# A change to a kernel

A Trainium2 kernel in raw Bass. Each change is traced through the code before it is run; then its result is given, and at the end why.

## The inputs

From the reference program:

~~~python
D_MODEL = 1024
BATCH = 1
SEQ = 128
DEPTH = 2
DEC_BATCH = 1
DEC_SEQ = 256
PAST_LEN = 128
GRID_W = 64
N_MIXERS = 2
N_LAYERS_A = (DEPTH + 1) // 2
N_LAYERS_B = DEPTH // 2
HD_A = 64
H_A = D_MODEL // (2 * HD_A)
H_B = 16
HD_B = D_MODEL // H_B
NA_KH = 8
NA_KW = 16
ROPE_BASE = 10000.0
N_GROUPS = 4
EXP_PER_GROUP = 8
N_EXPERTS = N_GROUPS * EXP_PER_GROUP
TOP_K = 2
D_EXPERT = 512
MOE_BLOCK = 128
Q_BLOCK = 128
LN_EPS = 1e-5
DEEPNORM_ALPHA = (2.0 * DEPTH) ** 0.25
DEEPNORM_BETA = (8.0 * DEPTH) ** -0.25
kernel_name = 'hybrid_diffattn_natten_hmoe_prefix_step'
_drawn_inputs = setup_inputs
def setup_inputs(seed: int = 0) -> dict:
    key = jax.random.key(seed)
    ks = jax.random.split(key, 26)
    f32 = jnp.float32
    D = D_MODEL
    def nrm(k, shape, scale):
        return jax.random.normal(k, shape, f32) * scale
    return {
        'x_prompt': nrm(ks[0], (BATCH, SEQ, D), 1.0),
        'x_sample': nrm(ks[1], (DEC_BATCH, DEC_SEQ, D), 1.0),
        'cache_a_k': nrm(ks[2], (DEC_BATCH, N_LAYERS_A, PAST_LEN, 2 * H_A, HD_A), 1.0),
        'cache_a_v': nrm(ks[3], (DEC_BATCH, N_LAYERS_A, PAST_LEN, H_A, 2 * HD_A), 1.0),
        'cache_b_k': nrm(ks[4], (DEC_BATCH, N_LAYERS_B, PAST_LEN, H_B, HD_B), 1.0),
        'cache_b_v': nrm(ks[5], (DEC_BATCH, N_LAYERS_B, PAST_LEN, H_B, HD_B), 1.0),
        'c': nrm(ks[6], (DEC_BATCH, D), 1.0),
        'c_ctx': nrm(ks[7], (D,), 1.0),
        'w_ada': nrm(ks[8], (DEPTH, D, 6 * D), 0.5 * D ** -0.5),
        'b_ada': nrm(ks[9], (DEPTH, 6 * D), 0.02),
        'ln_g': 1.0 + nrm(ks[10], (DEPTH, 2, D), 0.02),
        'ln_b': nrm(ks[11], (DEPTH, 2, D), 0.02),
        'w_qkv_a': nrm(ks[12], (N_LAYERS_A, D, 3 * D), D ** -0.5),
        'lam_a': nrm(ks[13], (N_LAYERS_A, 4, HD_A), 0.1),
        'subln_a': 1.0 + nrm(ks[14], (N_LAYERS_A, 2 * HD_A), 0.02),
        'w_o_a': nrm(ks[15], (N_LAYERS_A, D, D), DEEPNORM_BETA * D ** -0.5),
        'w_qkv_b': nrm(ks[16], (N_LAYERS_B, D, 3 * D), D ** -0.5),
        'rpb_b': nrm(ks[17], (N_LAYERS_B, H_B, 2 * NA_KH - 1, 2 * NA_KW - 1), 0.02),
        'w_o_b': nrm(ks[18], (N_LAYERS_B, D, D), DEEPNORM_BETA * D ** -0.5),
        'w_rg': nrm(ks[19], (DEPTH, D, N_GROUPS), D ** -0.5),
        'b_rg': nrm(ks[20], (DEPTH, N_GROUPS), 0.01),
        'w_re': nrm(ks[21], (DEPTH, D, N_EXPERTS), D ** -0.5),
        'b_re': nrm(ks[22], (DEPTH, N_EXPERTS), 0.01),
        'w_gate': nrm(ks[23], (DEPTH, N_EXPERTS, D, D_EXPERT), D ** -0.5),
        'w_up': nrm(ks[24], (DEPTH, N_EXPERTS, D, D_EXPERT), D ** -0.5),
        'w_down': nrm(ks[25], (DEPTH, N_EXPERTS, D_EXPERT, D), DEEPNORM_BETA * D_EXPERT ** -0.5),
    }
def setup_inputs(seed=0):
    import zlib
    import numpy as np
    out = dict(_drawn_inputs(seed))
    spreads = {}
    factors = {'cache_b_k': 6.238,
     'cache_b_v': 5.197,
     'lam_a': 8.0,
     'subln_a': 31.501,
     'rpb_b': 200.0,
     'b_rg': 54.463,
     'b_re': 64.0}
    for name, (base, spread) in spreads.items():
        noise = np.random.default_rng([zlib.crc32(name.encode()), seed]).standard_normal(out[name].shape)
        drawn = base * np.exp(spread * noise) if base else spread * noise
        out[name] = jnp.asarray(drawn.astype(out[name].dtype))
    for name, factor in factors.items():
        out[name] = (out[name] * factor).astype(out[name].dtype)
    return out
~~~

## The kernel

This version passes the check below. Parts that the changes do not touch are left out, as marked.

~~~python
from contextlib import ExitStack
import math
import numpy as np
import concourse.bass as bass
from concourse import mybir
P = 128
D = 1024
KD = D // P
NT = 3
LAYERS = 2
HEADS = 16
HD = 64
PAIRS = HEADS // 2
NE = 32
NG = 4
EPG = NE // NG
DE = 512
TOPK = 2
G = 4
BLK = P // G
FW = DE // G
W = 2 * FW
WD = D // G
NB = (NT * P * TOPK + NE * (BLK - 1)) // BLK
NBX = NB + 2
RING = 6
HALVES = 2
GU, DN = 4, 2
POOL_CHUNKS = (3, 5)
CH = 2048
GRID_W = 64
NA_KH, NA_KW = 8, 16
ROWS = 256 // GRID_W
BM = 6
SCALE = HD ** -0.5
# ... lines 36 to 42 left out
I32 = mybir.dt.int32
ACT = mybir.ActivationFunctionType
# ... lines 45 to 52 stand in the diff
T_NACT = T_CUM + N_CUM
T_NBLK, T_LAST, T_ODD, T_EVEN, T_N = (T_NACT + i for i in range(1, 6))
def constants():
# ... lines 56 to 73 left out
    start = np.clip(q - NA_KW // 2, 0, GRID_W - NA_KW)
    c[:, C_WIN:C_WIN + GRID_W] = np.where((k >= start) & (k < start + NA_KW), 0.0, -BIG)
# ... lines 76 to 81 stand in the diff
                    w_rg, b_rg, w_re, b_re, w_gate, w_up, w_down, consts,
                    y_prompt, y_sample, new_a_k, new_a_v, new_b_k, new_b_v):
    ctx = ExitStack()
    with ctx:
        def sb(name, shape, dt=F32):
            return ctx.enter_context(nc.sbuf_tensor(name, shape, dt))
        def overlay(tensors):
            with ExitStack() as s:
                return [s.enter_context(nc.sbuf_tensor(n, shape, dt)) for n, shape, dt in tensors]
        def sem(name):
            return ctx.enter_context(nc.semaphore(name))
        def sem2(name):
            return [sem(f"{name}_{l}") for l in range(LAYERS)]
        cst = sb("cst", [P, C_ZERO])
        x = sb("x", [P, NT, D])
        modb = sb("modb", [P, 4, D])
# ... lines 98 to 104 stand in the diff
        negm = sb("negm", [P, 2, 2])
        sums = sb("sums", [P, 2, 2])
        rsum = sb("rsum", [P, 2 * HEADS])
        st = sb("st", [P, 2, 6])
        mv = sb("mv", [P, NT, 2])
# ... lines 110 to 116 stand in the diff
        idy = sb("idy", [P, 1], I32)
        toki = sb("toki", [P, NBX], I32)
        idx = sb("idx", [P, 1], I32)
        tabi = sb("tabi", [1, T_N], I32)
# ... lines 121 to 137 stand in the diff
        prob = [hTf[:, 768 * (1 + i):768 * (2 + i)].rearrange("p (h n) -> p h n", h=2) for i in range(2)]
        probT = hTf[:, 2304:3072].rearrange("p (h n) -> p h n", h=2)
# ... lines 140 to 144 left out
        ps_t = ctx.enter_context(nc.psum_tensor("ps", [P, 8 * 512], F32))
        ps = ps_t[:, :].rearrange("p (b n) -> p b n", b=8)
        def tile_ps(t):
            return ps_t[:, 1024 * t:1024 * (t + 1)]
        ident = cst[:, C_ID:C_ID + P]
        ones = cst[:, C_ONE:C_ONE + P]
        tri = cst[:, C_TRI:C_TRI + P]
        mdram = nc.dram_tensor("mdram", (LAYERS, 2, 6 * D), F32).ap()
        xmod = nc.dram_tensor("xmod", (NT * P, D), F32).ap()
# ... lines 154 to 167 stand in the diff
        pad_zero, pad_done = sem("pad_zero"), sem("pad_done")
        hank_ld, flip_done, flip_used = sem("hank_ld"), sem("flip_done"), sem("flip_used")
        out_done = sem("out_done")
        ctx_ld = sem2("ctx_ld")
        h_rdy, hT_ps, hT_rdy = sem2("h_rdy"), sem2("hT_ps"), sem2("hT_rdy")
        qkv_done, qkv_ev = sem2("qkv_done"), sem2("qkv_ev")
        roped = sem("roped")
# ... lines 175 to 181 left out
        moe_land = [[sem(f"moe_land{l}_{i}") for i in range(RING)] for l in range(LAYERS)]
        gu_used, dn_used = sem2("gu_used"), sem2("dn_used")
        idx_rdy, idy_rdy, gath = sem2("idx_rdy"), sem2("idy_rdy"), sem2("gath")
        xs_rdy, hp_rdy, ht_done, sg_rdy, hm_rdy = sem2("xs_rdy"), sem2("hp_rdy"), sem2("ht_done"), sem2("sg_rdy"), sem2("hm_rdy")
# ... lines 186 to 203 stand in the diff
            return eng.value_load(tabi[0:1, bass.ds(col, 1)] if not isinstance(col, int) else tabi[0:1, col:col + 1],
                                  min_val=lo, max_val=hi)
        def wait_apart(eng, step, s, value):
            eng.wait_ge(s, value)
            eng.sem_inc(step, 1)
        def taken(l, s, start):
            return (gu_used[l], start * 2 + (s // 2 + 1)) if s < GU else (dn_used[l], start * 2 + (s - GU + 1))
        def read_up(b):
            return b * 2 + 4
# ... lines 213 to 256 stand in the diff
                    n = WO0[l] + cidx
                    sp.wait_ge(st_free, n + 1)
                    sp.dma_start(raw[:, n % RING, 0:nk * D].rearrange("p (k n) -> p k n", k=nk),
# ... lines 260 to 266 stand in the diff
                odd = table(sp, T_ODD, 0, 1)
                if HALVES == 2:
                    sp.wait_ge(xmod_w[l], 16)
                    sp.wait_ge(out_done, 32 * (l + 1))
                def load(i):
                    at = odd + i
                    e = table(sp, T_LIST + at, 0, NE - 1)
                    base = (at % HALVES) * RING
                    freed = table(sp, T_CUM + 2 - HALVES + at, 0, NB)
                    for s in range(RING):
                        if isinstance(i, int):
                            sp.wait_ge(st_free, MOE0[l] + s + 1)
                        else:
                            sp.wait_ge(*taken(l, s, freed))
                            sp.wait_ge(moe_land[l][s], i * 16 + 16)
                        dst = ring[:, bass.ds(base + s, 1), :]
                        if s < GU:
                            src = (w_gate, w_up)[s % 2][l, bass.ds(e, 1)]
                            src = src.rearrange("a (p k) n -> p (a k) n", k=KD)[:, 4 * (s // 2):4 * (s // 2) + 4, :]
                            dst = dst.rearrange("p a (k n) -> p (a k) n", k=4)
                        else:
                            src = w_down[l, bass.ds(e, 1)]
                            src = src.rearrange("a (c m p) n -> p (a c) m n", c=2, m=2)[:, s - GU, :, :]
                            dst = dst.rearrange("p a (m n) -> p (a m) n", m=2)
                        sp.dma_start(dst, src).then_inc(moe_land[l][s], 16)
# ... lines 292 to 299 stand in the diff
                pool.dma_start(bpad[hf], consts[0:HEADS * BM, C_ZERO:C_ZERO + P]).then_inc(pad_zero, 16)
            pool.wait_ge(pad_zero, 32)
# ... lines 302 to 304 left out
            def rows(l, cnd, vec):
                return mdram[l, cnd:cnd + 1, vec * D:(vec + 1) * D].to_broadcast([P, D])
            def load_mod(l, stage):
                for cnd in range(2):
                    for i, vec in enumerate((3 * stage + 1, 3 * stage)):
                        pool.dma_start(modb[:, 2 * cnd + i, :], rows(l, cnd, vec)).then_inc(mod_ld, 16)
            def load_ln(l, stage):
                for cnd in range(2):
# ... lines 313 to 322 stand in the diff
                pool.dma_start(vctx[:, :], cv[0, 0].rearrange("t h d -> t (h d)")).then_inc(ctx_ld[l], 16)
                if l == 1:
                    for r in range(2):
                        if r:
                            pool.wait_ge(flip_done, 6)
                        for hf in range(2):
                            src = bass.AP(tensor=bpad.tensor, offset=(hf * HEADS * BM + r * 8 * BM) * P,
# ... lines 330 to 333 left out
                            pool.dma_start(hank[64 * hf:64 * hf + 64, :].rearrange("p (a n) -> p a n", n=GRID_W),
                                           src).then_inc(hank_ld, 16)
                nk, nv = ((new_a_k, new_a_v), (new_b_k, new_b_v))[l]
                pool.wait_ge(qkv_ev[l], 6)
# ... lines 338 to 347 stand in the diff
                pool.wait_ge(xm_rdy[l], NT)
                pool.dma_start(xmod.rearrange("(t p) d -> p t d", p=P), qkv[:, :, 0:D]).then_inc(xmod_w[l], 16)
                pool.wait_ge(tok_rdy[l], 1)
                pool.wait_ge(tab_rdy[l], 1)
                n_blk = table(pool, T_NBLK, 24, NB)
# ... lines 353 to 362 left out
                def store(b):
# ... lines 364 to 367 left out
                    pool.indirect_dma_start(out=ybuf.rearrange("r (j w) -> (r j) w", j=G),
                                            out_offset=bass.IndirectOffsetOnAxis(ap=idy[:, 0:1], axis=0),
                                            in_=yo[:, :], in_offset=None).then_inc(y_wr[l], 16)
                def next_gather(b):
                    pool.wait_ge(xs_rdy[l], b + 1)
                    gather(b + 1)
# ... lines 374 to 382 stand in the diff
                with pool.Fori(1, n_blk) as b:
                    next_gather(b + 1)
                    store(b)
                wait_apart(pool, pool_steps, gath[l], n_blk * 16 + 32)
                wait_apart(pool, pool_steps, y_wr[l], n_blk * 16)
# ... lines 388 to 392 left out
            for t in range(NT):
                pool.wait_ge(x_rdy[1], t + 1)
                dst = y_prompt[0] if t == 0 else y_sample[0, (t - 1) * P:t * P, :]
                pool.dma_start(dst, x[:, t, :]).then_inc(out_done, 16)
            pool.wait_ge(out_done, 16 * (4 + NT))
        @block.scalar
        def _(act):
            small = 0
            def load(dst, src):
                nonlocal small
                act.dma_start(dst, src).then_inc(ld_small, 16)
                small += 16
# ... lines 405 to 425 stand in the diff
                for t in range(NT):
# ... lines 427 to 448 stand in the diff
                def exps(u):
                    t = u // PAIRS
# ... lines 451 to 455 left out
                    for h in range(2):
                        src = ps[:, 2 * (u % 2) + h, 0:n] if l == 0 else s_sb[:, h, 0:n]
                        ins = act.activation(e[:, h, 0:n], src, ACT.Exp, bias=negm[:, u % 2, h:h + 1],
                                             scale=SCALE if l == 0 else 1.0, accum_out=sums[:, u % 2, h:h + 1])
                    ins.then_inc(exp_done[l], 1)
                def take_pT(u):
# ... lines 462 to 467 left out
                    else:
                        act.activation(probT[:, :, 0:n], ps[:, 4:6, 0:n], ACT.Copy).then_inc(pT_ev[l], 1)
                def take_o(u):
                    if l == 0 and u % PAIRS == PAIRS - 1:
                        act.wait_ge(pv_done[l], u + 1)
                        act.activation(o[:, u // PAIRS, :], tile_ps(3), ACT.Copy).then_inc(o_ev[l], 1)
                exps(0)
                exps(1)
                for u in range(UNITS):
                    take_pT(u)
                    if u + 2 < UNITS:
                        exps(u + 2)
# ... lines 480 to 490 stand in the diff
                act.wait_ge(tab_rdy[l], 1)
                n_blk = table(act, T_NBLK, 24, NB)
                def body(b):
                    act.wait_ge(gu_used[l], read_up(b))
                    act.activation(sg[:, :], ps[:, 1, 0:FW], ACT.Silu).then_inc(sg_rdy[l], 1)
# ... lines 496 to 509 stand in the diff
            pe.sem_inc(st_free, RING)
            for l in range(LAYERS):
                pe.sem_inc(gu_used[l], 2)
                pe.sem_inc(dn_used[l], 2)
# ... lines 514 to 544 stand in the diff
                return a[:, k * P:(k + 1) * P]
            def transpose_tiles(src, ready, done, rows=by_stride):
                for t in range(NT):
                    pe.wait_ge(ready, t + 1)
                    for k in range(KD):
                        ins = nc.tensor.transpose(tile_ps(t)[:, k * P:(k + 1) * P], rows(src(t), k), ident)
                    ins.then_inc(done, 1)
            def project(lhs, nk, k0, slot, last, tile_done):
                for kk in range(nk):
                    k = k0 + kk
                    for t in range(NT):
                        for hf in range(2):
                            ins = mm(ps[:, 2 * t + hf, :], lhs[:, k, t * P:(t + 1) * P],
                                     raw[:, slot, kk * D + hf * 512:kk * D + (hf + 1) * 512],
                                     start=(k == 0), stop=(k == KD - 1))
# ... lines 560 to 575 stand in the diff
                            f = 6 * g + i
                            if f >= 2:
                                pe.wait_ge(flip_used, f - 1)
                            mm(ps[:, 6 + f % 2, :], cst[:, C_FLIP:C_FLIP + P], hank[:, i * 512:(i + 1) * 512],
# ... lines 580 to 585 stand in the diff
                pe.wait_ge(ctx_ld[l], 32)
                for j in range(PAIRS):
# ... lines 588 to 591 left out
                    for t in range(NT):
                        ins = nc.tensor.transpose(ps[:, bq, t * P:(t + 1) * P], qkv[:, t, j * P:(j + 1) * P], ident)
                    ins.then_inc(qk_ps[l], 1)
# ... lines 595 to 648 left out
                for cidx, nk in enumerate(WO_K):
                    n = WO0[l] + cidx
                    wait_chunk(pe, n)
# ... lines 652 to 662 stand in the diff
                        ins = mm(ps[:, 6, t * w36:(t + 1) * w36], hT[:, k, t * P:(t + 1) * P], wr[:, l, k, :],
# ... lines 664 to 670 stand in the diff
                    for i in range(t + 1):
                        mm(ps[:, 7, t * NE:(t + 1) * NE], tri if i == t else ones, a_all[:, i, :],
                           start=(i == 0), stop=(i == t))
                for t in range(NT):
                    ins = mm(ps[0:NE, 5, 0:1], a_all[:, t, :], ones[:, 0:1], start=(t == 0), stop=(t == NT - 1))
                ins.then_inc(rt_pe[l], 1)
# ... lines 677 to 679 left out
                mm(ps[:, 3, 0:NE], rt[0:NE, 640:768], tri[0:NE, 0:NE], start=True, stop=True).then_inc(rt_pe[l], 1)
# ... lines 681 to 708 left out
                def transpose_h(b):
                    pe.wait_ge(hp_rdy[l], b + 1)
                    nc.tensor.transpose(ps[:, 3, 0:P], hp[:, :], ident).then_inc(ht_done[l], 1)
                def down(b, slot, landed):
                    pe.wait_ge(hm_rdy[l], b + 1)
                    pe.wait_ge(yo_rdy[l], b + 1)
                    for c in range(2):
                        pe.wait_ge(moe_land[l][GU + c], landed)
                        for q in range(2):
                            for j in range(G):
                                ins = mm(ps[j * BLK:(j + 1) * BLK, 5, 0:WD], hm[:, 2 * c + q, :],
# ... lines 720 to 728 stand in the diff
                        landed = (at + even) * 16 + 16
                        first = table(pe, T_CUM + 1 + at, 0, NB)
                        end = table(pe, T_CUM + 2 + at, 1, NB)
                        with pe.Fori(first, end) as b:
# ... lines 733 to 758 stand in the diff
            chain(v.tensor_scalar(subg[:, :], subg[:, :], 1.0 - LAM_INIT, None, ALU.mult))
# ... lines 760 to 773 stand in the diff
                chain(v.tensor_scalar(ri, ri, -1.0, float(0x5F3759DF), ALU.mult, ALU.add))
# ... lines 775 to 778 left out
            def rsqrt(r, a, tmp):
                guess(r, a)
                for _ in range(3):
# ... lines 782 to 788 stand in the diff
                    chain(v.scalar_tensor_tensor(modb[:, sc, :], modb[:, sc, :], 1.0, lnb[:, 2, :], ALU.add, ALU.mult))
            def layer_norm(l, stage, src, ready):
                dve.wait_ge(lnb_ld, 64 * (2 * l + stage + 1))
                for t in range(NT):
# ... lines 793 to 796 left out
                    dve.drain()
# ... lines 798 to 800 left out
                for t in range(NT):
                    chain(v.tensor_scalar(x[:, t, :], x[:, t, :], mv[:, t, 0:1], rstd[:, t:t + 1], ALU.subtract, ALU.mult))
                    if ready is not None:
# ... lines 804 to 810 left out
                        else:
                            chain(v.tensor_tensor(qkv[:, t, 0:D], x[:, t, :], modb[:, sc, :], ALU.mult))
                            v.tensor_tensor(qkv[:, t, 0:D], qkv[:, t, 0:D], modb[:, sc + 1, :], ALU.add).then_inc(ready, 1)
                        if stage == 0:
                            dve.drain()
                if ready is not None:
                    dve.drain()
                    dve.sem_inc(mod_used, 1)
                for t in range(NT):
                    chain(v.tensor_tensor(x[:, t, :], x[:, t, :], lnb[:, 2, :], ALU.mult))
                    chain(v.tensor_tensor(x[:, t, :], x[:, t, :], lnb[:, 3, :], ALU.add))
                    if stage == 1:
# ... lines 823 to 831 stand in the diff
                            hv = qkv[:, t, g * D:(g + 1) * D].rearrange("p (h a b j) -> p h a b j", a=2, b=2, j=16)\
# ... lines 833 to 844 left out
                            v.tensor_tensor(x1, tmp[0], tmp[1], ALU.subtract)
# ... lines 846 to 853 stand in the diff
                                        ps[:, 6 + f % 2, :].rearrange("p (a n) -> p a n", n=GRID_W),
                                        cst[:, C_WIN:C_WIN + GRID_W].unsqueeze(1).to_broadcast([P, 8, GRID_W]),
# ... lines 856 to 859 left out
                def maxima(u):
                    t, j = u // PAIRS, u % PAIRS
                    n = keys[t]
                    sc = ps[:, 2 * (u % 2):2 * (u % 2) + 2, :]
# ... lines 864 to 961 left out
                a_all = col(384, 96).rearrange("p (t e) -> p t e", t=NT)
# ... lines 963 to 968 stand in the diff
                first_max(gl, NG, col(0, NT), oneg)
# ... lines 970 to 1090 left out
def kernel(**inputs):
# ... lines 1092 to 1097 left out
    for name in _INS:
        a = _np.ascontiguousarray(inputs[name])
        arrays[f"in_{name}_dram"] = a
        args.append(nc.dram_tensor(f"in_{name}_dram", a.shape, _mybir.dt.from_np(a.dtype), kind="ExternalInput").ap())
    a = constants()
    arrays["in_consts_dram"] = a
    args.append(nc.dram_tensor("in_consts_dram", a.shape, _mybir.dt.from_np(a.dtype), kind="ExternalInput").ap())
    for i, shape in enumerate(_OUTS):
        args.append(nc.dram_tensor(f"out_{i}_dram", shape, _mybir.dt.float32, kind="ExternalOutput").ap())
# ... lines 1107 to 1109 left out
~~~

## The check

Each version is built for the chip and then run in the instruction-level simulator with its race detector on. The run must end, and the outputs must be finite and agree with the reference within bounds. A version can fail by a data race, a semaphore race, a deadlock, NaN or inf, wrong values, a read of memory that it has not written, or a refusal by the build. The simulator fills memory that was never written with NaN and refuses most reads of bytes that still belong to an earlier tile.

## Change 1, to the kernel above

~~~diff
--- before.py
+++ after.py
@@ -45,8 +45,8 @@
 ALU = mybir.AluOpType
 AX = mybir.AxisListType.X
 NTHR = NT * P // BLK
-C_ID, C_POS, C_FLIP, C_TRI, C_ONE, C_IOTA, C_TOK, C_ROPE, C_WIN, C_THR, C_SPARE, C_PIECE, C_ZERO = np.cumsum(
-    [0, P, P, P, P, P, P, NT, 2 * 2 * 32, GRID_W, NTHR, 1, 1]).tolist()
+C_ID, C_POS, C_FLIP, C_TRI, C_ONE, C_IOTA, C_TOK, C_ROPE, C_WIN, C_THR, C_SPARE, C_PIECE, C_SEL, C_ZERO = np.cumsum(
+    [0, P, P, P, P, P, P, NT, 2 * 2 * 32, GRID_W, NTHR, 1, 1, P]).tolist()
 C_N = C_ZERO + P
 N_CUM = NE + 2
 T_LIST, T_CUM = 0, NE
@@ -76,6 +76,8 @@
     c[:, C_THR:C_THR + NTHR] = BLK * np.arange(NTHR)[None, :]
     c[:, C_SPARE] = TOPK * NT * P + 1 + p % BLK
     c[:, C_PIECE] = p // BLK
+    for j in range(G):
+        c[j, C_SEL + j * BLK:C_SEL + j * BLK + 2] = 1.0
     return c
 def backbone_kernel(nc, x_prompt, x_sample, cache_a_k, cache_a_v, cache_b_k, cache_b_v, c, c_ctx,
                     w_ada, b_ada, ln_g, ln_b, w_qkv_a, lam_a, subln_a, w_o_a, w_qkv_b, rpb_b, w_o_b,
@@ -98,7 +100,8 @@
         wr = sb("wr", [P, LAYERS, KD, NG + NE])
         br = sb("br", [P, LAYERS, NG + NE])
         condr = sb("condr", [P, 2, KD])
-        cond = sb("cond", [P, KD, 2])
+        cond = sb("cond", [P, KD, BLK])
+        modT = sb("modT", [P, 2, 2, KD])
         lamb = sb("lamb", [P, 4 * HD])
         lam = sb("lam", [P, 4])
         subg = sb("subg", [P, P])
@@ -110,7 +113,6 @@
         var = sb("var", [P, 8])
         newt = sb("newt", [P, 8])
         rstd = sb("rstd", [P, 8])
-        mbias = sb("mbias", [1, 512])
         gatew = sb("gatew", [P, 2, NT])
         sloti = sb("sloti", [P, 2 * NT], I32)
         rowi = sb("rowi", [P, NBX], I32)
@@ -121,17 +123,17 @@
         (ring,) = overlay([("ring", [P, 2 * RING, CH], F32)])
         raw = ring[:, 0:RING, :]
         sb("raw_region", [P, RING * CH])
-        mrow, badb = overlay([("mrow", [2, 6 * D], F32), ("badb", [2, 6 * D], F32)])
         qkv, hT, qT, kT, kctx, vctx, o = overlay([
             ("qkv", [P, NT, 3 * D], F32), ("hT", [P, KD, NT * P], F32), ("qT", [P, KD, NT * P], F32),
             ("kT", [P, KD, 4 * P], F32), ("kctx", [P, D], F32), ("vctx", [P, D], F32), ("o", [P, NT, D], F32)])
         sb("large_region", [P, 2 * RING * CH])
         rope, t1 = overlay([("rope", [P, 4, 512], F32), ("t1", [P, D], F32)])
         (btab,) = overlay([("btab", [P, HEADS * BM * GRID_W], F32)])
-        yo, xs, xg, sg, hp, hm, _, mst = overlay([
+        yo, xs, xg, sg, hp, hm, _, mst, mbias = overlay([
             ("yo", [P, WD], F32), ("xs", [P, KD, BLK], F32), ("xg", [P, WD], F32),
             ("sg", [P, FW], F32), ("hp", [P, FW], F32), ("hm", [P, G, BLK], F32),
-            ("small_gap", [P, 3136 - (WD + KD * BLK + WD + 3 * FW)], F32), ("mst", [2, 3, 512], F32)])
+            ("small_gap", [P, 3136 - (WD + KD * BLK + WD + 3 * FW)], F32), ("mst", [P, 2, 512], F32),
+            ("mbias", [G, 2, 512], F32)])
         sb("small_region", [P, 6144])
         hTf = hT[:, :, :].rearrange("p k n -> p (k n)")
         s_sb = hTf[:, 0:768].rearrange("p (h n) -> p h n", h=2)
@@ -154,14 +156,13 @@
         ybuf = nc.dram_tensor("ybuf", (TOPK * NT * P + BLK, D), F32).ap()
         bpad = nc.dram_tensor("bpad", (2, HEADS * BM, P), F32).ap()
         ld_small = sem("ld_small")
-        ld_bada = sem("ld_bada")
+        ld_x, ld_wr, cond_zero = sem("ld_x"), sem("ld_wr"), sem("cond_zero")
         st_land = [sem(f"st_land{i}") for i in range(RING)]
         st_free = sem("st_free")
         cond_rdy = sem("cond_rdy")
-        ada_evac = sem("ada_evac")
-        mrow_saved = sem("mrow_saved")
+        mt_ps, mt_rdy, hp_act, hp_dve = sem("mt_ps"), sem("mt_rdy"), sem("hp_act"), sem("hp_dve")
         mbias_ld = sem("mbias_ld")
-        mblk_saved = [sem(f"mblk_saved{i}") for i in range(3)]
+        mblk_saved = [sem(f"mblk_saved{i}") for i in range(2)]
         mblk_ev = sem("mblk_ev")
         mod_ld, mod_used, lnb_ld = sem("mod_ld"), sem("mod_used"), sem("lnb_ld")
         lam_rdy = sem("lam_rdy")
@@ -186,18 +187,26 @@
         yo_rdy, y_wr = sem2("yo_rdy"), sem2("y_wr")
         pool_steps, pe_steps = sem("pool_steps"), sem("pe_steps")
         yg_ld, x_rdy = sem2("yg_ld"), sem2("x_rdy")
-        ADA = 24
-        QKV0 = [ADA, 2 * ADA + 18]
-        WO0 = [q + 12 for q in QKV0]
-        ADA1 = [WO0[0] + RING, WO0[0] + RING + ADA // 2]
-        MOE0 = [ADA1[1], WO0[1] + RING]
+        QKV_A = KD
+        WO0 = [QKV_A + 12 + 2 * KD]
+        ADA1 = WO0[0] + RING
+        QKV_B = ADA1 + 3 * KD
+        WO0.append(QKV_B + 12)
+        MOE0 = [QKV_B, WO0[1] + RING]
+        def qkv_chunk(l, c):
+            return QKV_B + c if l else QKV_A + c + 2 * min(c, KD)
+        def ada_chunk(i, k):
+            if i == 0:
+                return k
+            if i < 3:
+                a = (i - 1) * KD + k
+                return qkv_chunk(0, a // 2) + 1 + a % 2
+            return ADA1 + (i - 3) * KD + k
         w_qkv, w_o = [w_qkv_a, w_qkv_b], [w_o_a, w_o_b]
         keys = [P, 3 * P, 3 * P]
         key0 = [0, P, P]
         UNITS = NT * PAIRS
-        def ada_end(b):
-            return RING + ADA1[b // 6] + 2 * (b % 6) + 2
-        ADA_BANK = (6, 7, 6, 7, 0, 7) + (7, 4) * 3
+        ADA_BANK = (6, 6, 7, 7, 6, 0)
         def wait_chunk(eng, n):
             eng.wait_ge(st_land[n % RING], 16 * (n // RING + 1))
         def table(eng, col, lo, hi):
@@ -213,44 +222,28 @@
         block = ctx.enter_context(nc.Block())
         @block.sync
         def _(sp):
-            with sp.Fori(0, 4) as m:
-                for s in range(RING):
-                    col = m * 1536 + (s // 2) * 512
-                    sp.wait_ge(st_free, m * RING + s + 1)
-                    sp.dma_start(
-                        raw[:, s, :].rearrange("p (k n) -> p k n", k=4),
-                        w_ada[0, :, bass.ds(col, 512)].rearrange("(p k) n -> p k n", k=KD)
-                        [:, 4 * (s % 2):4 * (s % 2) + 4, :]).then_inc(st_land[s], 16)
-            def load_bias(b):
-                if b:
-                    sp.wait_ge(st_free, ada_end(b - 1))
-                sp.dma_start(mbias[:, :], b_ada[1:2, b * 512:(b + 1) * 512]).then_inc(mbias_ld, 16)
-            def load_ada(half):
-                for i in range(6):
-                    b = 6 * half + i
-                    for c in range(2):
-                        n = ADA1[half] + 2 * i + c
-                        s = n % RING
-                        if half and i < 3:
-                            sp.wait_ge(*taken(0, s, n_blk))
-                        else:
-                            sp.wait_ge(st_free, n + 1)
-                        sp.dma_start(
-                            raw[:, s, :].rearrange("p (k n) -> p k n", k=4),
-                            w_ada[1, :, b * 512:(b + 1) * 512].rearrange("(p k) n -> p k n", k=KD)
-                            [:, 4 * c:4 * c + 4, :]).then_inc(st_land[s], 16)
-                    if i >= 2:
-                        load_bias(b - 2)
-                load_bias(6 * half + 4)
-                load_bias(6 * half + 5)
+            def load_ada(i, k):
+                n = ada_chunk(i, k)
+                lo = (i % 3) * CH
+                sp.wait_ge(st_free, n + 1)
+                if k == 0:
+                    sp.dma_start(mbias[:, i % 2, :], b_ada[i // 3, lo:lo + CH].rearrange("(j n) -> j n", j=G))\
+                        .then_inc(mbias_ld, 16)
+                sp.dma_start(raw[:, n % RING, :], w_ada[i // 3].rearrange("(p k) n -> p k n", k=KD)[:, k, lo:lo + CH])\
+                    .then_inc(st_land[n % RING], 16)
+            for k in range(KD):
+                load_ada(0, k)
             for l in range(LAYERS):
-                wq = w_qkv[l].rearrange("a (p k) n -> p (a k) n", k=KD)
+                wq = w_qkv[l].rearrange("a (k p) n -> p (a k) n", k=KD)
                 for cidx in range(12):
-                    n = QKV0[l] + cidx
+                    n = qkv_chunk(l, cidx)
                     g, ck = cidx // 4, cidx % 4
                     sp.wait_ge(st_free, n + 1)
                     sp.dma_start(raw[:, n % RING, :].rearrange("p (k n) -> p k n", k=2),
                                  wq[:, 2 * ck:2 * ck + 2, g * D:(g + 1) * D]).then_inc(st_land[n % RING], 16)
+                    if l == 0 and cidx < KD:
+                        for a in (2 * cidx, 2 * cidx + 1):
+                            load_ada(1 + a // KD, a % KD)
                 wo = w_o[l].rearrange("a (p k) n -> p (a k) n", k=KD)
                 k = 0
                 for cidx, nk in enumerate(WO_K):
@@ -260,7 +253,9 @@
                                  wo[:, k:k + nk, :]).then_inc(st_land[n % RING], 16)
                     k += nk
                 if l == 0:
-                    load_ada(0)
+                    for i in range(3, 6):
+                        for k in range(KD):
+                            load_ada(i, k)
                 sp.wait_ge(tab_rdy[l], 1)
                 n_blk = table(sp, T_NBLK, 24, NB)
                 n_act = table(sp, T_NACT, 2, NE)
@@ -292,8 +287,6 @@
                 load(0)
                 with sp.Fori(1, n_act - odd) as i:
                     load(i)
-                if l == 0:
-                    load_ada(1)
         @block.gpsimd
         def _(pool):
             for hf in range(2):
@@ -313,10 +306,6 @@
                     pool.dma_start(lnb[:, cnd, :], rows(l, cnd, 3 * stage + 2)).then_inc(lnb_ld, 16)
                 for i, w in enumerate((ln_g, ln_b)):
                     pool.dma_start(lnb[:, 2 + i, :], w[l, stage:stage + 1, :].to_broadcast([P, D])).then_inc(lnb_ld, 16)
-            pool.wait_ge(ada_evac, 3 + 12)
-            pool.dma_start(mdram[0], mrow[:, :]).then_inc(mrow_saved, 16)
-            pool.wait_ge(mrow_saved, 16)
-            load_mod(0, 0)
             for l in range(LAYERS):
                 ck, cv = ((cache_a_k, cache_a_v), (cache_b_k, cache_b_v))[l]
                 pool.dma_start(kctx[:, :], ck[0, 0].rearrange("t h d -> t (h d)")).then_inc(ctx_ld[l], 16)
@@ -338,10 +327,13 @@
                 pool.dma_start(nk[0, 0].rearrange("t h d -> t (h d)"), qkv[:, 0, D:2 * D]).then_inc(out_done, 16)
                 pool.wait_ge(qkv_ev[l], 9)
                 pool.dma_start(nv[0, 0].rearrange("t h d -> t (h d)"), qkv[:, 0, 2 * D:3 * D]).then_inc(out_done, 16)
-                pool.wait_ge(mod_used, 2 * l + 1)
-                if l == 1:
-                    for i in range(3):
-                        pool.wait_ge(mblk_saved[i], 64)
+                if l == 0:
+                    pool.wait_ge(mblk_saved[0], 32)
+                    pool.wait_ge(mblk_saved[1], 32)
+                else:
+                    pool.wait_ge(mod_used, 2)
+                    pool.wait_ge(mblk_saved[0], 64)
+                    pool.wait_ge(mblk_saved[1], 96)
                 load_mod(l, 1)
                 pool.wait_ge(pv_done[l], UNITS)
                 load_ln(l, 0)
@@ -374,9 +366,8 @@
                 gather(0)
                 next_gather(0)
                 if l == 0:
-                    pool.wait_ge(mod_used, 2)
-                    for i in range(3):
-                        pool.wait_ge(mblk_saved[i], 32)
+                    pool.wait_ge(mod_used, 1)
+                    pool.wait_ge(mblk_saved[1], 64)
                     load_mod(1, 0)
                 next_gather(1)
                 store(0)
@@ -405,21 +396,42 @@
             load(condr[:, 0, :], c_ctx.rearrange("(p k) -> p k", k=KD))
             load(condr[:, 1, :], c[0].rearrange("(p k) -> p k", k=KD))
             load(cst[:, :], consts[:, 0:C_ZERO])
+            act.dma_start(x[:, 0, :], x_prompt[0]).then_inc(ld_x, 16)
+            act.dma_start(x[:, 1:3, :], x_sample[0].rearrange("(t p) d -> p t d", p=P)).then_inc(ld_x, 16)
             act.wait_ge(ld_small, small)
-            act.activation(cond[:, :, :].rearrange("p k c -> p c k"), condr[:, :, :], ACT.Silu).then_inc(cond_rdy, 1)
-            act.dma_start(badb[:, :], b_ada[0:1, :].to_broadcast([2, 6 * D])).then_inc(ld_bada, 16)
-            load(x[:, 0, :], x_prompt[0])
-            load(x[:, 1:3, :], x_sample[0].rearrange("(t p) d -> p t d", p=P))
+            act.wait_ge(cond_zero, 1)
+            act.activation(cond[:, :, 0:2].rearrange("p k c -> p c k"), condr[:, :, :], ACT.Silu).then_inc(cond_rdy, 1)
+            load(lamb[:, :], lam_a.rearrange("a f d -> a (f d)").to_broadcast([P, 4 * HD]))
+            load(subg[:, :], subln_a.to_broadcast([P, P]))
+            def take_ada(i):
+                act.wait_ge(st_free, RING + ada_chunk(i, KD - 1) + 1)
+                if i == 2:
+                    act.wait_ge(mt_ps, 1)
+                elif i > 2:
+                    act.wait_ge(mblk_saved[i % 2], 32 * (i // 2))
+                act.activation(mst[:, i % 2, :], ps[:, ADA_BANK[i], :], ACT.Copy).then_inc(mblk_ev, 1)
+                if i:
+                    act.wait_ge(mblk_ev, i + 1)
+                    lo = (i % 3) * CH
+                    for c in range(2):
+                        act.dma_start(mdram[i // 3, c, lo:lo + CH].rearrange("(j n) -> j n", j=G), mst[c:P:BLK, i % 2, :])\
+                            .then_inc(mblk_saved[i % 2], 16)
+            take_ada(0)
+            act.wait_ge(mt_rdy, 1)
+            for k in range(KD):
+                act.activation(hT[:, k, P:3 * P].rearrange("p (t n) -> p t n", t=2),
+                               ps_t[:, 1024:3072].rearrange("p (t k n) -> p k t n", t=2, k=KD)[:, k],
+                               ACT.Identity, bias=modT[:, 0, 1, k:k + 1], scale=modT[:, 1, 1, k:k + 1]).then_inc(hp_act, 1)
+            def load_wr(dst, src):
+                act.dma_start(dst, src).then_inc(ld_wr, 16)
             for l in range(LAYERS):
                 for w, lo, hi in ((w_rg, 0, NG), (w_re, NG, NG + NE)):
                     rows = w[l].rearrange("(j r h b) n -> b r j h n", j=G, h=2, b=G)
                     for b in range(G):
                         for j in range(G):
-                            load(wr[b * BLK:(b + 1) * BLK, l, 2 * j:2 * j + 2, lo:hi], rows[b, :, j])
-                load(br[:, l, 0:NG], b_rg[l:l + 1, :].to_broadcast([P, NG]))
-                load(br[:, l, NG:], b_re[l:l + 1, :].to_broadcast([P, NE]))
-            load(lamb[:, :], lam_a.rearrange("a f d -> a (f d)").to_broadcast([P, 4 * HD]))
-            load(subg[:, :], subln_a.to_broadcast([P, P]))
+                            load_wr(wr[b * BLK:(b + 1) * BLK, l, 2 * j:2 * j + 2, lo:hi], rows[b, :, j])
+                load_wr(br[:, l, 0:NG], b_rg[l:l + 1, :].to_broadcast([P, NG]))
+                load_wr(br[:, l, NG:], b_re[l:l + 1, :].to_broadcast([P, NE]))
             act.wait_ge(lam_rdy, 1)
             act.activation(lam[:, 2:4], lam[:, 0:2], ACT.Exp).then_inc(lam_rdy, 1)
             def take_transposed(dst, done, ready):
@@ -427,22 +439,18 @@
                     act.wait_ge(done, t + 1)
                     act.activation(dst[:, :, t * P:(t + 1) * P], tile_ps(t).rearrange("p (k n) -> p k n", k=KD),
                                    ACT.Copy).then_inc(ready, 1)
-            def take_ada(b):
-                act.wait_ge(st_free, ada_end(b))
-                if b >= 3:
-                    act.wait_ge(mblk_saved[b % 3], 16 * (b // 3))
-                act.activation(mst[:, b % 3, :], ps[0:2, ADA_BANK[b], :], ACT.Copy).then_inc(mblk_ev, 1)
-                act.wait_ge(mblk_ev, b + 1)
-                act.dma_start(mdram[1, :, b * 512:(b + 1) * 512], mst[:, b % 3, :]).then_inc(mblk_saved[b % 3], 16)
             for l in range(LAYERS):
-                take_transposed(hT, hT_ps[l], hT_rdy[l])
+                if l:
+                    take_transposed(hT, hT_ps[l], hT_rdy[l])
                 for g in range(3):
                     for t in range(NT):
                         if t < NT - 1:
                             act.wait_ge(qkv_done[l], 2 * g + t + 1)
                         else:
-                            act.wait_ge(st_free, RING + QKV0[l] + 4 * (g + 1))
+                            act.wait_ge(st_free, RING + qkv_chunk(l, 4 * g + 3) + 1)
                         act.activation(qkv[:, t, g * D:(g + 1) * D], tile_ps(t), ACT.Copy).then_inc(qkv_ev[l], 1)
+                    if l == 0 and g < 2:
+                        take_ada(1 + g)
                 for j in range(PAIRS):
                     act.wait_ge(qk_ps[l], 2 * j + 1)
                     act.activation(qT[:, j, :], ps[:, 4 + 2 * (j % 2), 0:NT * P], ACT.Copy).then_inc(qT_ev[l], 1)
@@ -480,11 +488,11 @@
                     take_o(u)
                 take_transposed(oT, oT_ps[l], oT_rdy[l])
                 if l == 0:
-                    for b in range(4):
-                        take_ada(b)
+                    take_ada(3)
+                    take_ada(4)
                 take_transposed(hT, xT_ps[l], xT_rdy[l])
                 if l == 0:
-                    take_ada(4)
+                    take_ada(5)
                 rx = rt[:, 64:64 + 15]
                 act.wait_ge(rt_dve[l], 1)
                 act.activation(rx, rx, ACT.Exp).then_inc(rt_act[l], 1)
@@ -496,14 +504,9 @@
                     act.wait_ge(ht_done[l], b + 1)
                     act.activation(hm[:, :, :], ps[:, 3, 0:P].rearrange("p (j n) -> p j n", j=G), ACT.Copy)\
                         .then_inc(hm_rdy[l], 1)
-                if l == 0:
-                    take_ada(5)
                 body(0)
                 with act.Fori(1, n_blk) as b:
                     body(b)
-                if l == 0:
-                    for b in range(6, 12):
-                        take_ada(b)
         @block.tensor
         def _(pe):
             mm = nc.tensor.matmul
@@ -514,31 +517,18 @@
                 for s in range(RING):
                     pe.sem_inc(moe_land[l][s], 16)
             pe.wait_ge(cond_rdy, 1)
-            with pe.Fori(0, 4) as m:
-                for s in range(RING):
-                    pe.wait_ge(st_land[s], (m + 1) * 16)
-                    if s % 2 == 0:
-                        pe.wait_ge(ada_evac, m * 3 + s // 2 + 1)
-                    for kk in range(4):
-                        k = 4 * (s % 2) + kk
-                        ins = mm(ps[0:2, s // 2, :], cond[:, k, :], raw[:, s, kk * 512:(kk + 1) * 512],
-                                 start=(k == 0), stop=(k == KD - 1))
-                    ins.then_inc(st_free, 1)
-            def ada_block(b):
-                out = ps[0:2, ADA_BANK[b], :]
-                if b >= 2:
-                    pe.wait_ge(mblk_ev, b - 1)
-                for c in range(2):
-                    n = ADA1[b // 6] + 2 * (b % 6) + c
-                    wait_chunk(pe, n)
-                    for kk in range(4):
-                        k = 4 * c + kk
-                        ins = mm(out, cond[:, k, :], raw[:, n % RING, kk * 512:(kk + 1) * 512],
-                                 start=(k == 0), stop=False)
-                    if c == 0:
-                        ins.then_inc(st_free, 1)
-                pe.wait_ge(mbias_ld, 16 * (b + 1))
-                mm(out, cst[0:1, C_ONE:C_ONE + 2], mbias[:, :], start=False, stop=True).then_inc(st_free, 1)
+            def ada_wave(i, k):
+                if k == 0:
+                    pe.wait_ge(mbias_ld, 16 * (i + 1))
+                    for j in range(G):
+                        mm(ps[j * BLK:(j + 1) * BLK, ADA_BANK[i], :], cst[0:G, C_SEL + j * BLK:C_SEL + (j + 1) * BLK],
+                           mbias[:, i % 2, :], start=True, stop=False)
+                n = ada_chunk(i, k)
+                wait_chunk(pe, n)
+                for j in range(G):
+                    ins = mm(ps[j * BLK:(j + 1) * BLK, ADA_BANK[i], :], cond[:, k, :],
+                             raw[:, n % RING, j * 512:(j + 1) * 512], start=False, stop=(k == KD - 1))
+                ins.then_inc(st_free, 1)
             def by_stride(a, k):
                 return a.rearrange("p (c k) -> p k c", k=KD)[:, k, :]
             def by_run(a, k):
@@ -560,16 +550,34 @@
                         if tile_done is not None and last and kk == nk - 1 and t < NT - 1:
                             ins.then_inc(tile_done, 1)
                 ins.then_inc(st_free, 1)
+            pe.wait_ge(ld_x, 32)
+            for t in range(NT):
+                for k in range(KD):
+                    nc.tensor.transpose(tile_ps(t)[:, k * P:(k + 1) * P], by_run(x[:, t, :], k), ident)
+            for k in range(KD):
+                ada_wave(0, k)
+            pe.wait_ge(mblk_ev, 1)
+            for kk in range(4):
+                ins = nc.tensor.transpose(ps[:, 7, kk * P:(kk + 1) * P], mst[:, 0, kk * P:(kk + 1) * P], ident)
+            ins.then_inc(mt_ps, 1)
             for l in range(LAYERS):
-                transpose_tiles(lambda t: qkv[:, t, 0:D], h_rdy[l], hT_ps[l])
-                pe.wait_ge(hT_rdy[l], NT)
+                if l == 0:
+                    pe.wait_ge(hp_act, KD)
+                    pe.wait_ge(hp_dve, KD)
+                else:
+                    pe.wait_ge(mblk_ev, 6)
+                    transpose_tiles(lambda t: qkv[:, t, 0:D], h_rdy[l], hT_ps[l], by_run)
+                    pe.wait_ge(hT_rdy[l], NT)
                 for g in range(3):
                     if g:
                         pe.wait_ge(qkv_ev[l], 3 * g)
                     for ck in range(4):
-                        n = QKV0[l] + 4 * g + ck
+                        n = qkv_chunk(l, 4 * g + ck)
                         wait_chunk(pe, n)
                         project(hT, 2, 2 * ck, n % RING, ck == 3, qkv_done[l])
+                        if l == 0 and g < 2:
+                            for kk in (2 * ck, 2 * ck + 1):
+                                ada_wave(1 + g, kk)
                     if l == 1 and g < 2:
                         pe.wait_ge(hank_ld, 32 * (g + 1))
                         for i in range(6):
@@ -580,6 +588,7 @@
                                start=True, stop=True).then_inc(flip_done, 1)
                 if l == 0:
                     pe.wait_ge(roped, 4)
+                    pe.wait_ge(mblk_ev, 3)
                 else:
                     pe.wait_ge(flip_used, 12)
                 pe.wait_ge(qkv_ev[l], 9)
@@ -652,11 +661,14 @@
                     project(oT, nk, k, n % RING, False, None)
                     k += nk
                 if l == 0:
-                    for b in range(4):
-                        ada_block(b)
-                    pe.wait_ge(mblk_ev, 4)
+                    for i in (3, 4):
+                        for k in range(KD):
+                            ada_wave(i, k)
                 transpose_tiles(lambda t: qkv[:, t, 0:D], xm_rdy[l], xT_ps[l], by_run)
                 pe.wait_ge(xT_rdy[l], NT)
+                if l == 0:
+                    pe.wait_ge(ld_wr, 16 * LAYERS * (2 * G * G + 2))
+                    pe.wait_ge(mblk_ev, 5)
                 w36 = NG + NE
                 for t in range(NT):
                     for k in range(KD):
@@ -664,7 +676,8 @@
                                  start=(k == 0), stop=(k == KD - 1))
                 ins.then_inc(rt_pe[l], 1)
                 if l == 0:
-                    ada_block(4)
+                    for k in range(KD):
+                        ada_wave(5, k)
                 pe.wait_ge(rt_dve[l], 2)
                 a_all = rt[:, 384:480].rearrange("p (t e) -> p t e", t=NT)
                 for t in range(NT):
@@ -720,9 +733,6 @@
                                          ring[:, slot + GU + c, q * D + j * WD:q * D + (j + 1) * WD],
                                          start=(c + q == 0), stop=(c + q == 2))
                         ins.then_inc(dn_used[l], 1)
-                if l == 0:
-                    ada_block(5)
-                    pe.wait_ge(mblk_ev, 5)
                 with pe.Fori(0, n_act // HALVES) as pair:
                     for half in range(HALVES):
                         at = pair * HALVES + half
@@ -733,26 +743,25 @@
                             gate_up(b, half * RING, landed)
                             transpose_h(b)
                             down(b, half * RING, landed)
-                if l == 0:
-                    for b in range(6, 12):
-                        ada_block(b)
-                    pe.wait_ge(mblk_ev, 12)
         @block.vector
         def _(dve):
             v = nc.vector
             def chain(ins):
                 dve.drain()
                 return ins
-            dve.sem_inc(ada_evac, 3)
+            v.memset(cond[:, :, :], 0.0).then_inc(cond_zero, 1)
             for l in range(LAYERS):
                 dve.sem_inc(yo_rdy[l], 1)
-            dve.wait_ge(ld_bada, 16)
-            with dve.Fori(0, 4) as m:
-                for i in range(3):
-                    dve.wait_ge(st_free, m * RING + RING + 2 * i + 2)
-                    at = bass.ds(m * 1536 + i * 512, 512)
-                    v.tensor_tensor(mrow[:, at], ps[0:2, i, :], badb[:, at], ALU.add).then_inc(ada_evac, 1)
-            dve.wait_ge(ld_small, 16 * (3 + 2 + (2 + 2 * G * G) * LAYERS + 2))
+            dve.wait_ge(mt_ps, 1)
+            mt = ps[:, 7, :].rearrange("p (k v h c) -> p v c h k", k=4, v=2, h=2)
+            v.tensor_copy(modT[:, 0, :, :].rearrange("p c (h k) -> p c h k", h=2), mt[:, 0, 0:2])
+            v.tensor_scalar(modT[:, 1, :, :].rearrange("p c (h k) -> p c h k", h=2), mt[:, 1, 0:2], 1.0, None, ALU.add)
+            dve.drain()
+            dve.sem_inc(mt_rdy, 1)
+            for k in range(KD):
+                v.tensor_scalar(hT[:, k, 0:P], tile_ps(0)[:, k * P:(k + 1) * P], modT[:, 1, 0, k:k + 1],
+                                modT[:, 0, 0, k:k + 1], ALU.mult, ALU.add).then_inc(hp_dve, 1)
+            dve.wait_ge(ld_small, 16 * (3 + 2))
             lv = lamb[:, :].rearrange("p (a b d) -> p a b d", a=2, b=2)
             chain(v.tensor_tensor(lv[:, :, 0, :], lv[:, :, 0, :], lv[:, :, 1, :], ALU.mult))
             v.tensor_reduce(lam[:, 0:2], lv[:, :, 0, :], AX, ALU.add).then_inc(lam_rdy, 1)
@@ -760,14 +769,6 @@
             dve.wait_ge(lam_rdy, 2)
             chain(v.tensor_tensor(lam[:, 0:1], lam[:, 2:3], lam[:, 3:4], ALU.subtract))
             chain(v.tensor_scalar(lam[:, 0:1], lam[:, 0:1], LAM_INIT, None, ALU.add))
-            def modulate(l, stage, ready):
-                dve.wait_ge(mod_ld, 64 * (2 * l + stage + 1))
-                for t in range(NT):
-                    sc = 0 if t == 0 else 2
-                    chain(v.scalar_tensor_tensor(qkv[:, t, 0:D], modb[:, sc, :], 1.0, x[:, t, :], ALU.add, ALU.mult))
-                    v.tensor_tensor(qkv[:, t, 0:D], qkv[:, t, 0:D], modb[:, sc + 1, :], ALU.add).then_inc(ready, 1)
-                dve.drain()
-                dve.sem_inc(mod_used, 1)
             def guess(r, a):
                 ri = r.bitcast(I32)
                 chain(v.tensor_single_scalar(ri, a.bitcast(I32), 1, op=ALU.arith_shift_right))
@@ -782,7 +783,7 @@
                     newton(r, a, tmp)
             def fold(l, stage):
                 dve.wait_ge(lnb_ld, 64 * (2 * l + stage + 1))
-                dve.wait_ge(mod_ld, 64 * (2 * l + stage + 2))
+                dve.wait_ge(mod_ld, 64 * (2 * l + stage + 1))
                 for sc in (0, 2):
                     chain(v.scalar_tensor_tensor(t1[:, :], modb[:, sc, :], 1.0, lnb[:, 3, :], ALU.add, ALU.mult))
                     v.tensor_tensor(modb[:, sc + 1, :], t1[:, :], modb[:, sc + 1, :], ALU.add)
@@ -823,9 +824,6 @@
                         dve.sem_inc(x_rdy[l], 1)
             for l in range(LAYERS):
                 if l == 0:
-                    dve.wait_ge(mrow_saved, 16)
-                if l == 0:
-                    modulate(l, 0, h_rdy[l])
                     for g in range(2):
                         dve.wait_ge(qkv_ev[l], 3 * (g + 1))
                         for t in range(1, NT):
@@ -846,8 +844,8 @@
                             v.tensor_tensor(x2, tmp[2], tmp[3], ALU.add).then_inc(roped, 1)
                             dve.drain()
                 else:
-                    for i in range(3):
-                        dve.wait_ge(mblk_saved[i], 64)
+                    dve.wait_ge(mblk_saved[0], 64)
+                    dve.wait_ge(mblk_saved[1], 96)
                     for f in range(12):
                         dve.wait_ge(flip_done, f + 1)
                         v.tensor_tensor(btab[:, f * 512:(f + 1) * 512].rearrange("p (a n) -> p a n", n=GRID_W),
@@ -963,6 +961,7 @@
                 e1 = col(480, 96).rearrange("p (t e) -> p t e", t=NT)
                 e2 = col(1024, 96).rearrange("p (t e) -> p t e", t=NT)
                 dve.wait_ge(rt_pe[l], 1)
+                dve.wait_ge(ld_wr, 16 * LAYERS * (2 * G * G + 2))
                 chain(v.tensor_tensor(lg, ps[:, 6, 0:NT * 36].rearrange("p (t n) -> p t n", t=NT),
                                       br[:, l, :].unsqueeze(1).to_broadcast([P, NT, 36]), ALU.add))
                 oneg = col(32, NT * NG).rearrange("p (t n) -> p t n", t=NT)
~~~

### Trace

1. Hunks in order.
- Constants: `C_SEL` is added (P columns) with two ones per 32-column group on rows 0..3.
- Buffers: `cond` grows to [P,KD,32] and `modT` is new. `mrow` and `badb` go. `mst` becomes [P,2,512]; `mbias` becomes [4,2,512] in the small region.
- Semaphores: `ld_x`, `ld_wr`, `cond_zero`, `mt_ps`, `mt_rdy`, `hp_act`, `hp_dve` are added; `mblk_saved` has 2 entries.
- Chunk numbering: `ada_chunk`, `qkv_chunk`, `ADA1`, `MOE0`, `ADA_BANK = (6, 6, 7, 7, 6, 0)`.
- SP: 8 ada chunks first, 16 interleaved with QKV of layer 0, 24 after WO; `load_ada(1)` after the experts is gone.
- Pool: new waits on `mblk_saved`; `load_mod(0, 0)` is gone.
- ACT: x loads, `take_ada(0..5)`, half of the modulated hT, `load_wr`.
- PE: `ada_wave`, early transposes, new waits on `mblk_ev` and `ld_wr`.
- DVE: `cond` memset, `modT`, hT tile 0, changed thresholds.

2. Chunk numbers. QKV_A=8, WO0[0]=8+12+16=36, ADA1=42, QKV_B=66, WO0[1]=78, MOE0=[66,84]. For layer 0, `qkv_chunk(0,0)`=8 with ada at 9 and 10. `qkv_chunk(0,7)`=29 with ada at 30 and 31. `qkv_chunk(0,8)`=32, and the last is 35. PE consumes in the same order: project, then waves `2*ck` and `2*ck+1`. Numbers close without a gap.

3. Small region. `rope` and `t1` end at float 3072. `mst` starts at 3136 and ends at 4160; `mbias` ends at 5184, below 6144. Only `btab` (6144 floats) overlaps them, and DVE waits on `mblk_saved` before filling it. No overlap is found in layer 0.

4. `mbias` reuse. i=2 overwrites slot 0 after `st_free` reaches ada_chunk(2,0)+1 = 22, so 16 chunks are consumed and wave 0 (chunks 0..7) is over. i=3 waits 43, so 37 are consumed; wave 1 ended at chunk 19. i=4 waits 51 (45 consumed; wave 2 ended at 31). i=5 waits 59 (53 consumed; wave 3 ended at 49). Closed.

5. First wave. Is `cond` complete? DVE memsets all 32 columns and increments `cond_zero`; ACT waits 1, writes columns 0:2, and increments `cond_rdy`, which PE waits for. The bias matmul has K=4 and M=32 with `start=True` in each quadrant, output at partition 32j. By the Trainium skill's PSUM page, `first_mm` clears the bank on the written quadrant only, so the four groups in one bank do not disturb one another.

6. `modT` layout. Transposed column 32j+c holds element j*512+kk*128+p, and j = 2v+h gives `(k v h c)`; k = 4h+kk. v=0 is shift and v=1 scale. hT tiles match `by_run`, and `wq` is now `(k p)`. PE waits `hp_act` 8 and `hp_dve` 8 before overwriting banks 0..5. Closed by those two waits.

7. PSUM banks of the waves. Wave 1 in bank 6 follows `mblk_ev` 1. Wave 2 in bank 7 follows DVE's read of `mt`, since `hp_dve` comes after it. The attention start waits `mblk_ev` 3. Router logits in bank 6 wait `mblk_ev` 5. Wave 5 uses bank 0 after `xT_rdy`. These are ordered.

8. `mst` reuse on ACT. The code is
`elif i > 2: act.wait_ge(mblk_saved[i % 2], 32 * (i // 2))`, and increments come only under `if i:` as two DMAs of 16 each onto `mblk_saved[i % 2]`.
- i=0: no wait, no DMA. Slot 0 semaphore: 0.
- i=1: no wait; semaphore 1 reaches 32.
- i=2: waits `mt_ps` 1; semaphore 0 reaches 32.
- i=3: waits semaphore 1 at 32*1 = 32. Met; it then reaches 64.
- i=4: waits semaphore 0 at 32*2 = 64. Only i=2 has contributed, so the value is 32.
Can anything else supply the other 32? The next contribution to semaphore 0 is the pair of DMAs of i=4 itself, issued after the wait by the same queue. i=5 goes to semaphore 1.

9. Is a hidden increment plausible? The final waits on Pool and DVE are `mblk_saved[0], 64` and `mblk_saved[1], 96`. Those are exactly the totals of i=2,4 and of i=1,3,5. The old version's only user was `take_ada` too: 12 blocks over 3 semaphores, 4*16 = 64 each, matching its old final wait of 64. So no omitted increment raises entry 0, and the wait before i=4 asks for the total that exists only after i=4.

10. Who stalls. ACT runs `take_ada(3)`, then blocks in `take_ada(4)` in layer 0. `take_transposed(hT, xT_ps[l], xT_rdy[l])` is behind it, so PE, after wave 4 and its transposes, waits for ever at `pe.wait_ge(xT_rdy[l], NT)`. Router logits never come; DVE waits at `rt_pe`, while SP and Pool wait at `tab_rdy`. The values do not depend on timing, so every schedule stops here.

11. SP after the experts. With `load_ada(1)` went its `taken(0, s, n_blk)` waits. Now QKV_B chunks n=66..71 wait `st_free` 67..72. PE starts with 6 and has consumed 66 chunks before the experts, so `st_free` is already 72. The last expert load is at the odd `at` (pairs of halves) and its `freed` covers only experts up to n_act-3, so expert n_act-2 in ring slots 0..5 may still be read while SP overwrites `raw[:, 0..5]`. This is a true unordered write, but it lies after the point of step 10 and is not reached.

12. Other counts. ACT's `ld_small` 48 covers three loads, and DVE's 80 covers two more. `ld_wr` total is 16*2*(2*16+2), as both waiters ask. `mod_ld` drops by one stage everywhere printed. `mod_used` gives 1 before `load_mod(1, 0)` if only stage 1 of layer 0 has signalled, which is consistent. These do not fault.

13. Weighing. Two faults stand: the self-waiting `take_ada(4)`, certain and in layer 0 before routing, and the missing wait before QKV_B loads, which comes later. No race was found in the earlier part. The expected first failure is that the run stops, with ACT waiting on `mblk_saved[0]` for 64 at value 32.

Verdict before the run: it deadlocks (chance of passing: 2 in 100).

### Result

The version deadlocked.

~~~text
DeadlockException: Deadlock detected!
simulate(): machine quiescent with 6 timeline(s) still parked — deadlock:
  Core 0: ACT waits for an instruction of its own.
  The program has branches, so an instruction said to be still to come may never run.
  Core 0: ACT is stuck at I-1318 (Activation, kernel.py:412): mblk_saved0 (Sem117) is 32 and must be >= 64. ACT I-1320 (DMACopy, kernel.py:417) would add 16, but comes 1 instruction after this wait, on the same engine; 1 more instruction would add to it.
  Core 0: DVE is stuck at I-4456 (EventSemaphore, just before kernel.py:965): rt_pe_0 (Sem179) is 0 and must be >= 1. PE I-2515 (Matmult, kernel.py:675) would add 1, but comes 24 instructions after I-2491, where PE is stuck; 4 more instructions would add to it.
  Core 0: PE is stuck at I-2491 (EventSemaphore, just before kernel.py:675): xT_rdy_0 (Sem177) is 0 and must be >= 3. ACT I-1323 (Activation, kernel.py:440) would add 1, but comes 3 instructions after I-1318, where ACT is stuck; 2 more instructions would add to it.
  Core 0: PL is stuck at I-775 (EventSemaphore, just before kernel.py:213): tok_rdy_0 (Sem187) is 0 and must be >= 1. DVE I-4601 (TensorScalarPtr, kernel.py:1046) would add 1, but comes 137 instructions after I-4456, where DVE is stuck.
  Core 0: SP is stuck at I-187 (DMACopy, kernel.py:232): st_free (Sem110) is 64 and must be >= 65. PE I-2525 (Matmult, kernel.py:529) would add 1, but comes 32 instructions after I-2491, where PE is stuck; 25 more instructions would add to it.
~~~

## Trying a fix

Steps 8 and 10 found it: ACT at I-1318 has mblk_saved0 at 32 and asks 64. Slot 0 never saves wave 0, so the wait must count (i - 1) // 2 saves. Step 11's missing expert wait before the six QKV_B loads needs mending too.

~~~diff
--- before.py
+++ after.py
@@ -239,5 +239,8 @@
                     n = qkv_chunk(l, cidx)
                     g, ck = cidx // 4, cidx % 4
-                    sp.wait_ge(st_free, n + 1)
+                    if l == 1 and cidx < RING:
+                        sp.wait_ge(*taken(0, n % RING, n_blk))
+                    else:
+                        sp.wait_ge(st_free, n + 1)
                     sp.dma_start(raw[:, n % RING, :].rearrange("p (k n) -> p k n", k=2),
                                  wq[:, 2 * ck:2 * ck + 2, g * D:(g + 1) * D]).then_inc(st_land[n % RING], 16)
@@ -409,5 +412,5 @@
                     act.wait_ge(mt_ps, 1)
                 elif i > 2:
-                    act.wait_ge(mblk_saved[i % 2], 32 * (i // 2))
+                    act.wait_ge(mblk_saved[i % 2], 32 * ((i - 1) // 2))
                 act.activation(mst[:, i % 2, :], ps[:, ADA_BANK[i], :], ACT.Copy).then_inc(mblk_ev, 1)
                 if i:
~~~

The ACT waits become 32, 32 and 64 for i = 3, 4, 5, each the total already issued for that slot; the final 64 and 96 stay right. Chunks 66 to 71 now wait for the last block's reads: both counters end at 2 * n_blk + 2, the most that taken asks, so SP cannot stall there. Expert and layer 1 code has not yet run with this change, and a race in left-out lines remains the main risk. Chance of passing: 83 in 100.

The patched version passed the check.

The run confirms that the corrected ACT waits end the deadlock; the patched version was not run on a chip. No run tested the `taken` hunk alone. It adds more order than needed: `n_blk` also waits for the last expert, which reads the other ring half, so the first six layer 1 loads also wait for reads that do not touch their slots. That `gu_used` ends at 2 * n_blk + 2 is likely only, since `gate_up` is left out.

## Why change 1 failed

The deciding rule comes from the code and the message: a wait cannot need an increment that its own queue issues later. Before the change `16 * (b // 3)` was exact, because every block from 0 on was saved. A chip would hang too (not run): the Trainium skill's hang-debugging page lists unsatisfiable semaphore waits as a cause.

The second fault is step 11's by the code; no run showed it. Its rule: a load over a ring slot must be ordered after the slot's last reads. The removed `load_ada(1)` gave that order with `taken(0, s, n_blk)`.

The trace in hindsight. The forecast before the run was right, and by the real cause. Step 8 decided it, with step 9 ruling out a hidden increment by totals.

Step 1 is loose where it gives ACT "half of the modulated hT": ACT writes columns P to 3P, two of the three tiles, and DVE writes the first; nothing rests on it. Step 10 is false where it says "SP and Pool wait at `tab_rdy`". SP is held inside `load_ada`, before the load of chunk 64 (58 chunks consumed plus the initial 6), and Pool at `tok_rdy_0`, which its code waits on before `tab_rdy`.

Step 11's second fault is not settled by the results: the first run stopped earlier, and the patched version mended both places at once. The code supports it. The last reads of ring slots 0..5 are those of the expert at position n_act − 2, so a wait up to the end of that expert would be enough, where the patched version waits for all `n_blk` blocks.

To carry over. When semaphores are rotated over buffer slots and some use of a slot skips its increment, tabulate each wait against the increments of the earlier uses, separately for each slot. When removed loads carried the only waits on a ring's last readers, check which loads now reuse those slots first.
